# A change to a kernel

A Trainium2 kernel in Tile. Each change is traced through the code before it is run; then its result is given, and at the end why.

## The inputs

From the reference program:

~~~python
D_MODEL = 1024
BATCH = 1
SEQ = 1024
DEPTH = 2
HEAD_DIM = 64
N_HEADS_TOTAL = D_MODEL // HEAD_DIM
N_MEM_HEADS = 4
N_MIX_HEADS = N_HEADS_TOTAL - N_MEM_HEADS
D_MIX = N_MIX_HEADS * HEAD_DIM
D_MEMQ = N_MEM_HEADS * HEAD_DIM
MEM_TOKENS = 256
D_FF = 2816
CONV_WIDTH = 3
ROPE_THETA = 10000.0
Q_BLOCK = 128
DILATED_BRANCHES = ((128, 1), (512, 4), (2048, 16))
N_MIXERS = 2
N_A_LAYERS = (DEPTH + 1) // 2
N_B_LAYERS = DEPTH // 2
FOX_IN = 3 * D_MIX + N_MIX_HEADS + D_MEMQ
DIL_IN = 3 * D_MIX + D_MEMQ
NORM_EPS = 1e-6
NEG = -1e30
kernel_name = 'hybrid_fox_dilated_memory_convffn'
_drawn_inputs = setup_inputs
def setup_inputs(seed: int = 0) -> dict:
    key = jax.random.key(seed)
    ks = jax.random.split(key, 16)
    f32 = jnp.float32
    nrm = lambda k, shape, scale: jax.random.normal(k, shape, f32) * scale
    forget_bias_init = 3.0
    return {
        'x': nrm(ks[0], (BATCH, SEQ, D_MODEL), 1.0),
        'mem': nrm(ks[1], (BATCH, MEM_TOKENS, D_MODEL), 1.0),
        'norm_mix': 1.0 + nrm(ks[2], (DEPTH, D_MODEL), 0.1),
        'norm_mem': 1.0 + nrm(ks[3], (DEPTH, D_MODEL), 0.1),
        'norm_ffn': 1.0 + nrm(ks[4], (DEPTH, D_MODEL), 0.1),
        'w_in_fox': nrm(ks[5], (N_A_LAYERS, D_MODEL, FOX_IN), D_MODEL ** -0.5),
        'b_forget': forget_bias_init + nrm(ks[6], (N_A_LAYERS, N_MIX_HEADS), 0.5),
        'w_in_dil': nrm(ks[7], (N_B_LAYERS, D_MODEL, DIL_IN), D_MODEL ** -0.5),
        'w_mem_kv': nrm(ks[8], (DEPTH, D_MODEL, 2 * D_MEMQ), D_MODEL ** -0.5),
        'w_out': nrm(ks[9], (DEPTH, D_MODEL, D_MODEL), D_MODEL ** -0.5),
        'w_up': nrm(ks[10], (DEPTH, D_MODEL, 2 * D_FF), D_MODEL ** -0.5),
        'conv_w': nrm(ks[11], (DEPTH, CONV_WIDTH, 2 * D_FF), CONV_WIDTH ** -0.5),
        'conv_b': nrm(ks[12], (DEPTH, 2 * D_FF), 0.02),
        'w_down': nrm(ks[13], (DEPTH, D_FF, D_MODEL), D_FF ** -0.5),
        'norm_final': 1.0 + nrm(ks[14], (D_MODEL,), 0.1),
    }
def setup_inputs(seed=0):
    import zlib
    import numpy as np
    out = dict(_drawn_inputs(seed))
    spreads = {}
    factors = {'norm_mem': 4.923, 'conv_b': 2.773}
    for name, (base, spread) in spreads.items():
        noise = np.random.default_rng([zlib.crc32(name.encode()), seed]).standard_normal(out[name].shape)
        drawn = base * np.exp(spread * noise) if base else spread * noise
        out[name] = __import__('jax').numpy.asarray(drawn.astype(out[name].dtype))
    for name, factor in factors.items():
        out[name] = (out[name] * factor).astype(out[name].dtype)
    return out
~~~

## The kernel

This version passes the check below.

~~~python
import itertools
import concourse.bass as bass
from concourse import mybir
from concourse._compat import with_exitstack
F32 = mybir.dt.float32
R32 = mybir.dt.float32r
BF16 = mybir.dt.bfloat16
AF = mybir.ActivationFunctionType
ALU = mybir.AluOpType
AX = mybir.AxisListType
P = 128
T = 1024
KD = 8
NT = T // P
HT = 512
MT = 256
NMIX = 12
NPAIR = NMIX // 2
FFC = 22
GROUPS = [4, 4, 4, 4, 2, 4]
EPS = 1e-6
WC = 512
BIG = 3.0e38
@with_exitstack
def trunk(ctx, tc, a, out):
    nc = tc.nc
    sb = ctx.enter_context(tc.tile_pool(name="sb", bufs=1))
    pp = ctx.enter_context(tc.tile_pool(name="ps", bufs=1, space=bass.MemoryType.PSUM))
    dram = ctx.enter_context(tc.tile_pool(name="dram", bufs=1, space=bass.MemoryType.DRAM))
    def big(name, dt=R32):
        return sb.tile([P, 8, 2 * P], dt, tag="v", name=name, bufs=3)
    def qk(name, dt=R32):
        return sb.tile([P, T], dt, tag="qk", name=name, bufs=10)
    def ptt(name, shape, dt=R32):
        return sb.tile(shape, dt, tag="pt", name=name, bufs=6)
    def yt(name):
        return sb.tile([P, T], F32, tag="P", name=name, bufs=3)
    def tab(name):
        return sb.tile([P, T], F32, tag="tab", name=name, bufs=3)
    def sqt(name, dt=F32):
        return sb.tile([P, HT], dt, tag="sq", name=name, bufs=5)
    def small(name, w=4, tag="m", bufs=8):
        return sb.tile([P, w], F32, tag=tag, name=name, bufs=bufs)
    NB = {"s": 3, "p": 2, "tp": 2, "o": 1}
    def bank(tag, name="bk"):
        return pp.tile([P, HT], F32, tag=tag, name=name, bufs=NB[tag])
    def psp():
        return bank("p")
    rot = {}
    def bank_of(key, tags):
        rot[key] = rot.get(key, -1) + 1
        return bank(tags[rot[key] % len(tags)])
    ident = sb.tile([P, P], F32, name="ident")
    ones = sb.tile([P, P], F32, name="ones")
    identb = sb.tile([P, P], BF16, name="identb")
    trim = sb.tile([P, P], BF16, name="trim")
    gains = sb.tile([P, 7, KD], F32, name="gains")
    mhalf = sb.tile([P, 4], F32, name="mhalf")
    zero = sb.tile([P, MT], BF16, name="zero")
    nc.vector.memset(ones, 1.0)
    nc.vector.memset(mhalf, -0.5)
    nc.vector.memset(zero, 0.0)
    nc.scalar.dma_start(gains, a["gains"])
    nc.scalar.dma_start(ident, a["c_ident"])
    nc.scalar.dma_start(identb, a["c_identb"])
    nc.scalar.dma_start(trim, a["c_trim"])
    o_scr = [[dram.tile([P, T], F32, name=f"oscr{l}_{c}") for c in range(KD)] for l in range(2)]
    h_scr = [[dram.tile([P, HT], F32, name=f"hscr{c}_{h}") for h in range(2)] for c in range(KD)]
    c_scr = dram.tile([NMIX, T], F32, name="cscr")
    def move(dst, src):
        nc.sync.dma_start(dst.bitcast(F32) if dst.dtype == R32 else dst,
                          src.bitcast(F32) if src.dtype == R32 else src)
    def load_w(src, cols=1024):
        hi = sb.tile([P, 1024], R32, tag="whi", name="whi", bufs=3)
        lo = sb.tile([P, 1024], R32, tag="wlo", name="wlo", bufs=3)
        if len(src.shape) == 3:
            src = src.rearrange("p k n -> p (k n)")
        for c0 in range(0, cols, WC):
            w = slice(c0, min(cols, c0 + WC))
            n = w.stop - w.start
            raw = sb.tile([P, WC], F32, tag="wraw", name="wraw", bufs=4)
            nc.sync.dma_start(raw[:, :n], src[:, w])
            nc.scalar.copy(hi[:, w], raw[:, :n])
            nc.gpsimd.tensor_tensor(lo[:, w], raw[:, :n], hi[:, w].bitcast(F32), op=ALU.subtract)
        return hi, lo
    def x_tiles(half):
        return (sb.tile([P, KD, HT], R32, tag=f"xh{half}", name=f"xh{half}"),
                sb.tile([P, KD, HT], R32, tag=f"xl{half}", name=f"xl{half}"))
    def norm_rb(acc, psum, n=4):
        return list(norm_stages(acc, psum, n))[-1]
    def norm_stages(acc, psum, n=4):
        st = psum()
        for t in range(n):
            nc.tensor.matmul(st[:, t:t + 1], lhsT=acc[:, t * P:(t + 1) * P], rhs=ones[:, 0:1], start=True, stop=True)
        ms = small("nms")
        nc.vector.tensor_scalar(ms[:, :n], st[:, :n], 1.0 / T, EPS, op0=ALU.mult, op1=ALU.add)
        rs = small("nrs")
        nc.gpsimd.tensor_tensor(rs[:, :n], ms[:, :n], mhalf[:, :n], op=ALU.pow)
        dg = sqt("dg").rearrange("p (n q) -> p n q", n=4)
        nc.vector.tensor_tensor(dg[:, :n, :], ident.unsqueeze(1).to_broadcast([P, n, P]),
                                rs[:, :n].unsqueeze(2).to_broadcast([P, n, P]), op=ALU.mult)
        yield None
        rb = psum()
        nc.tensor.matmul(rb[:, :n * P], lhsT=ones, rhs=dg[:, :n, :], start=True, stop=True)
        yield rb
    def square_acc(acc, h, first, sq=None):
        w = h.shape[-1]
        if first:
            nc.scalar.activation(acc[:, :w], h, AF.Square)
            return
        sq = (sq or sqt)("sq")
        nc.scalar.activation(sq[:, :w], h, AF.Square)
        nc.vector.tensor_tensor(acc[:, :w], acc[:, :w], sq[:, :w], op=ALU.add)
    def norm_split(h_k, rb, gi, hi, lo):
        for k in range(KD):
            w = h_k(k).shape[-1]
            xn = sqt("xn")
            nc.vector.scalar_tensor_tensor(xn[:, :w], h_k(k), gains[:, gi, k:k + 1], rb[:, :w],
                                           op0=ALU.mult, op1=ALU.mult)
            nc.scalar.copy(hi(k), xn[:, :w])
            eng = nc.gpsimd if k % 2 else nc.vector
            eng.tensor_tensor(lo(k), xn[:, :w], hi(k).bitcast(F32), op=ALU.subtract)
    def mm3g(ps, whi, wlo, xhi, xlo, nk, cost=0):
        for k in range(nk):
            nc.tensor.matmul(ps, lhsT=whi(k), rhs=xhi(k), start=(k == 0), stop=False)
            nc.tensor.matmul(ps, lhsT=whi(k), rhs=xlo(k), start=False, stop=False)
            nc.tensor.matmul(ps, lhsT=wlo(k), rhs=xhi(k), start=False, stop=(k == nk - 1))
            yield 3 * cost
    def run(g):
        for _ in g:
            pass
    def mm3(*args):
        run(mm3g(*args))
    def cols(w, n=P):
        return lambda k: w[:, k * n:(k + 1) * n]
    def put_v(dst, ps):
        s = ps.rearrange("p (h d) -> p h d", h=2)
        f = dst.rearrange("p h (s d) -> p (h s) d", s=2)
        dh = f[:, 0::3, :]
        nc.scalar.copy(dh, s)
        nc.vector.tensor_tensor(f[:, 1:3, :], s, dh.bitcast(F32), op=ALU.subtract)
    X = [None, None]
    O = {}
    H = {}
    PART = {}
    KORD = list(range(NPAIR - 2)) + [NPAIR, NPAIR + 1, NPAIR - 2, NPAIR - 1]
    def h_tiles(half):
        if half == 0:
            t = [big("h0", F32).rearrange("p a b -> p (a b)").rearrange("p (n t) -> p n t", n=4) for _ in range(2)]
            H[0] = lambda n: t[n // 4][:, n % 4, :]
        else:
            t = big("h1", F32).rearrange("p a b -> p (a b)").rearrange("p (n t) -> p n t", n=4)
            u = [yt("h1").rearrange("p (n t) -> p n t", n=2) for _ in range(2)]
            H[1] = lambda n: t[:, n, :] if n < 4 else u[n // 2 - 2][:, n % 2, :]
    def load_h(l, n, half, dst=None):
        nc.sync.dma_start((dst or H[half])(n), a["xT"][:, n, half * HT:half * HT + HT] if l == 0 else h_scr[n][half])
    def load_o(l, half, cs):
        if (l, half) not in O:
            O[l, half] = x_tiles(half)
        oh, ol = O[l, half]
        for c in cs:
            raw = sqt("oraw")
            nc.sync.dma_start(raw, o_scr[l][c][:, half * HT:half * HT + HT])
            nc.scalar.copy(oh[:, c, :], raw)
            nc.gpsimd.tensor_tensor(ol[:, c, :], raw, oh[:, c, :].bitcast(F32), op=ALU.subtract)
    def residual(ps, n, half, src=None):
        nc.vector.tensor_tensor(H[half](n), (src or H[half])(n), ps, op=ALU.add)
    def x_split(half, rb, gi):
        X[half] = x_tiles(half)
        xh, xl = X[half]
        norm_split(H[half], rb, gi, lambda k: xh[:, k, :], lambda k: xl[:, k, :])
    def out_final(l, half, acc, psum):
        oh, ol = O[l, half]
        c = NPAIR - 1
        hi, lo = load_w(a["wol"][l])
        for n in range(KD):
            ps = psum(n)
            mm3(ps, lambda k: cols(hi)(n), lambda k: cols(lo)(n), lambda k: oh[:, c, :], lambda k: ol[:, c, :], 1)
            residual(ps, n, half, PART[l] if half else None)
            square_acc(acc, H[half](n), n == 0)
            yield n
    def attention_phase(l):
        with tc.manual_schedule(engines={mybir.EngineType.PE}):
            if l == 0:
                z = small("z", NT * NMIX, "z", 1).rearrange("p (t h) -> p t h", t=NT)
                bfb = small("bfb", NMIX, "bfb", 1)
                nc.scalar.dma_start(bfb, a["bf"])
            vts = {}
            def proj_v(g):
                wf = (l == 0 and g == 0)
                n = 268 if wf else 256
                kb = 3 if wf else 4
                hl, tiles = [], []
                def half_of(half):
                    if half == 0:
                        if wf:
                            hl.extend(load_w(a["wvf"][:, 3 * i:min(3 * i + 3, KD), :], cols=n * min(3, KD - 3 * i))
                                      for i in range(3))
                        else:
                            hl.extend(load_w(a[f"wv{l}"][g, i]) for i in range(2))
                        tiles.extend(big("vt").rearrange("p t (h d) -> p t h d", h=2) for _ in range(2))
                        vts[2 * g], vts[2 * g + 1] = tiles
                    xh, xl = X[half]
                    for tt in range(4):
                        t = 4 * half + tt
                        ts_ = slice(tt * P, tt * P + P)
                        ps = psp()
                        yield from mm3g(ps[:, :n], lambda k: xh[:, k, ts_], lambda k: xl[:, k, ts_],
                                        lambda k: hl[k // kb][0][:, (k % kb) * n:(k % kb) * n + n],
                                        lambda k: hl[k // kb][1][:, (k % kb) * n:(k % kb) * n + n], KD, 113)
                        if wf:
                            nc.vector.tensor_tensor(z[:, t, :], ps[:, 256:268], bfb, op=ALU.add)
                        for pr in range(2):
                            put_v(tiles[pr][:, t, :, :], ps[:, pr * P:(pr + 1) * P])
                return half_of(0), half_of(1)
            def proj_fm(hl, half, rope):
                hi, lo = hl
                hs = slice(half * HT, half * HT + HT)
                xh, xl = X[half]
                ps = psp()
                yield from mm3g(ps, cols(hi), cols(lo), lambda k: xh[:, k, :], lambda k: xl[:, k, :], KD, 216)
                if not rope:
                    return ps, nc.vector
                q, qs = sqt("ropeq"), sqt("ropeqs")
                for b in range(4):
                    nc.scalar.copy(qs[32 * b:32 * b + 32, :], ps[32 * (b ^ 1):32 * (b ^ 1) + 32, :])
                nc.vector.tensor_tensor(q, ps, ropec[:, hs], op=ALU.mult)
                nc.gpsimd.tensor_tensor(qs, qs, ropes[:, hs], op=ALU.mult)
                nc.vector.tensor_tensor(q, q, qs, op=ALU.add)
                return q, nc.gpsimd
            def proj_q(wi, half, dst, rope):
                if half == 0:
                    dst["w" + str(wi)] = load_w(a[f"wq{l}"][wi])
                    dst["q"] = qk("qa"), qk("qb")
                src, eng = yield from proj_fm(dst["w" + str(wi)], half, rope)
                hs = slice(half * HT, half * HT + HT)
                for i, t in enumerate(dst["q"]):
                    r, o = slice(64 * i, 64 * i + 64), slice(64 - 64 * i, 128 - 64 * i)
                    nc.scalar.copy(t[r, hs], src[r, :])
                    eng.tensor_tensor(t[o, hs], src[r, :], t[r, hs].bitcast(F32), op=ALU.subtract)
            def proj_k(wi, half, dst, rope):
                if half == 0:
                    dst["w" + str(wi)] = load_w(a[f"wq{l}"][wi])
                    dst["k"], dst["kl"] = (qk("ka"), qk("kb")), qk("kl")
                src, eng = yield from proj_fm(dst["w" + str(wi)], half, rope)
                hs = slice(half * HT, half * HT + HT)
                for i, t in enumerate(dst["k"]):
                    r, o = slice(64 * i, 64 * i + 64), slice(64 - 64 * i, 128 - 64 * i)
                    nc.scalar.copy(t[r, hs], src[r, :])
                    move(t[o, hs], t[r, hs])
                    eng.tensor_tensor(dst["kl"][r, hs], src[r, :], t[r, hs].bitcast(F32), op=ALU.subtract)
            ops = {p: {} for p in range(NPAIR)}
            def proj_qk(p, half):
                yield from proj_q(2 + 2 * p, half, ops[p], l == 1)
                yield from proj_k(3 + 2 * p, half, ops[p], l == 1)
            def scores(y, m, qst, q2, kst, k2, i, nk, bias, tri):
                qs = slice(i * P, (i + 1) * P)
                npc = (nk + HT - 1) // HT
                for pc in range(npc):
                    c0, c1 = pc * HT, min(nk, pc * HT + HT)
                    s = bank("s")
                    mask = tri and pc == npc - 1
                    sw = s[:, :c1 - c0]
                    nc.tensor.matmul(sw, lhsT=qst[:, qs], rhs=kst[:, c0:c1], start=True, stop=False)
                    nc.tensor.matmul(sw, lhsT=q2[:, qs], rhs=k2[:, c0:c1], start=False, stop=not mask)
                    if mask:
                        nc.tensor.matmul(s[:, c1 - c0 - P:c1 - c0], lhsT=identb, rhs=trim, start=False, stop=True)
                    nc.vector.tensor_tensor_reduce(
                        out=y[:, c0:c1], in0=sw, in1=bias(c0, c1), scale=-0.125,
                        scalar=BIG if pc == 0 else m[:, pc - 1:pc],
                        op0=ALU.add, op1=ALU.min, accum_out=m[:, pc:pc + 1])
                nc.scalar.activation(y[:, :nk], y[:, :nk], AF.Exp, bias=m[:, npc - 1:npc], scale=-1.0,
                                     accum_out=m[:, 2:3])
                nc.vector.reciprocal(m[:, 3:4], m[:, 2:3])
                nc.vector.tensor_scalar(y[:, :nk], y[:, :nk], m[:, 3:4], None, op0=ALU.mult)
            def transpose_p(y, j0, nj, ph, pl):
                tp = bank("tp").rearrange("p (j q) -> p j q", j=4)
                for jj in range(nj):
                    j = j0 + jj
                    nc.tensor.transpose(tp[:, jj, :], y[:, j * P:(j + 1) * P], ident)
                nc.scalar.copy(ph, tp[:, :nj, :])
                nc.vector.tensor_tensor(pl, tp[:, :nj, :], ph.bitcast(F32), op=ALU.subtract)
            def fold(o, odd, c, half):
                rows = slice(64, 128) if odd else slice(0, 64)
                other = slice(0, 64) if odd else slice(64, 128)
                t = sqt("fold")
                nc.scalar.copy(t[rows, :], o[other, :])
                nc.vector.tensor_tensor(t[rows, :], o[rows, :], t[rows, :], op=ALU.add)
                if c == NPAIR - 1:
                    oh, ol = O[l, half]
                    nc.scalar.copy(oh[rows, c, :], t[rows, :])
                    nc.vector.tensor_tensor(ol[rows, c, :], t[rows, :], oh[rows, c, :].bitcast(F32), op=ALU.subtract)
                    return
                nc.sync.dma_start(o_scr[l][c][rows, half * HT:half * HT + HT], t[rows, :])
            def new_m():
                return small("m")
            def mem_kv(kms, vm):
                mh = [ptt(f"mh{i}", [P, 4, MT]) for i in range(2)]
                ml = [ptt(f"ml{i}", [P, 4, MT]) for i in range(2)]
                macc = sqt("macc")
                mT = [yt(f"mT{i}").rearrange("p (k t) -> p k t", k=4) for i in range(2)]
                for i in range(2):
                    nc.sync.dma_start(mT[i], a["memT"][:, 4 * i:4 * i + 4, :])
                for k in range(KD):
                    square_acc(macc, mT[k // 4][:, k % 4, :], k == 0)
                rb = norm_rb(macc, psp, 2)
                mhk, mlk = (lambda k: mh[k // 4][:, k % 4, :]), (lambda k: ml[k // 4][:, k % 4, :])
                norm_split(lambda k: mT[k // 4][:, k % 4, :], rb, 3 * l + 1, mhk, mlk)
                for c in range(2):
                    hi, lo = load_w(a["wkm"][l, c])
                    ps = psp()
                    mm3(ps[:, :MT], cols(hi), cols(lo), mhk, mlk, KD)
                    t = sqt("kmn", R32).rearrange("p (x t) -> p x t", x=2)
                    nc.scalar.copy(t[:, 0, :], ps[:, :MT])
                    nc.vector.tensor_tensor(t[:, 1, :], ps[:, :MT], t[:, 0, :].bitcast(F32), op=ALU.subtract)
                    for half in range(2):
                        src = t[half * 64:half * 64 + 64, :, :]
                        move(kms[c][0:64, :, half, :], src)
                        move(kms[c][64:128, :, half, :], src)
                hl = [load_w(a["wvm"][l, i]) for i in range(2)]
                for t in range(2):
                    ps = psp()
                    ts_ = slice(t * P, (t + 1) * P)
                    mm3(ps[:, :256], lambda k: mhk(k)[:, ts_], lambda k: mlk(k)[:, ts_],
                        lambda k: cols(hl[k // 4][0], 256)(k % 4), lambda k: cols(hl[k // 4][1], 256)(k % 4), KD)
                    for pr in range(2):
                        put_v(vm[:, t, 2 * pr:2 * pr + 2, :], ps[:, pr * P:(pr + 1) * P])
            def x_norm(half):
                hs = slice(half * HT, half * HT + HT)
                acc = sqt("xacc")
                xs = []
                for k in range(0, KD, 2):
                    t = yt("xT") if half and k < 4 else ptt("xT", [P, T], F32)
                    t = t.rearrange("p (k t) -> p k t", k=2)
                    xs.append(t)
                    for kk in range(2):
                        nc.sync.dma_start(t[:, kk, :], a["xT"][:, k + kk, hs])
                        square_acc(acc, t[:, kk, :], k + kk == 0,
                                   lambda name: sb.tile([P, HT], F32, tag="v", name=name, bufs=3))
                rb = norm_rb(acc, psp)
                X[half] = x_tiles(half)
                xh, xl = X[half]
                norm_split(lambda k: xs[k // 2][:, k % 2, :], rb, 0, lambda k: xh[:, k, :], lambda k: xl[:, k, :])
            def mem_attn(qms, kms, vm):
                st = {}
                seq = [(c, hh, i) for c in range(2) for hh in range(2) for i in range(NT)]
                D = 2
                for s in range(len(seq) + D + 1):
                    if s < len(seq):
                        c, hh, i = seq[s]
                        y, m = sqt("ym"), new_m()
                        q, km = qms[c][hh], kms[c]
                        scores(y, m, q, q, km[:, 0, hh, :], km[:, 1, hh, :], i, MT, lambda c0, c1: zero, False)
                        st[s] = y
                    b = s - D - 1
                    if b >= 0 and seq[b][2] % 2 == 1:
                        c, hh, i = seq[b]
                        if i % 4 == 1:
                            st["o"] = bank("o")
                        q0 = (i // 2 % 2) * MT
                        pt = st.pop(("pt", b // 2))
                        for j in range(2):
                            for x in range(2):
                                nc.tensor.matmul(st["o"][:, q0:q0 + MT], lhsT=vm[:, j, 2 * c + hh, :],
                                                 rhs=pt[:, x, j, :], start=(j == 0 and x == 0), stop=(j == 1 and x == 1))
                        if i % 4 == 3:
                            fold(st["o"], hh == 1, NPAIR + c, i // 4)
                    b = s - D
                    if 0 <= b < len(seq):
                        i = seq[b][2]
                        if i % 2 == 0:
                            st["pt", b // 2] = ptt("ptm", [P, 2, 2, MT])
                        pt = st["pt", b // 2]
                        iw = slice((i % 2) * P, (i % 2 + 1) * P)
                        transpose_p(st.pop(b), 0, 2, pt[:, 0, :, iw], pt[:, 1, :, iw])
                    yield 0
            def early_o(half):
                load_o(l, half, KORD[:-2])
                return
                yield
            def out_part(half):
                load_o(l, half, KORD[-2:-1])
                oh, ol = O[l, half]
                if half == 0:
                    h_tiles(0)
                    dst = H[0]
                else:
                    hp = [qk("hp", F32).rearrange("p (n t) -> p n t", n=2) for _ in range(4)]
                    dst = PART[l] = lambda n: hp[n // 2][:, n % 2, :]
                for n in range(KD):
                    load_h(l, n, half, dst)
                for n in range(KD):
                    hi, lo = load_w(a["wo"][l, n])
                    ps = psp()
                    yield from mm3g(ps, lambda k: cols(hi)(KORD[k]), lambda k: cols(lo)(KORD[k]),
                                    lambda k: oh[:, KORD[k], :], lambda k: ol[:, KORD[k], :], KD - 1, 216)
                    nc.vector.tensor_tensor(dst(n), dst(n), ps, op=ALU.add)
            def out_last():
                acc = sqt("acc")
                for n in out_final(l, 0, acc, lambda n: psp()):
                    yield 648
                g = norm_stages(acc, psp)
                while True:
                    yield None
                    rb = next(g)
                    if rb is not None:
                        break
                x_split(0, rb, 3 * l + 2)
            def forget():
                cu = yt("cu")
                nc.scalar.dma_start(cu, a["c_cum"])
                w = NT * NMIX
                zf = z.rearrange("p t h -> p (t h)")
                e = [sqt(f"fz{i}")[:, :w] for i in range(4)]
                nc.vector.scalar_tensor_tensor(e[0], zf, -1.0, zf, op0=ALU.mult, op1=ALU.max)
                nc.scalar.activation(e[0], e[0], AF.Exp, scale=-1.0)
                nc.vector.tensor_scalar(e[1], e[0], 1.0, None, op0=ALU.add)
                nc.vector.tensor_scalar(e[2], e[1], -1.0, None, op0=ALU.add)
                nc.vector.tensor_tensor(e[0], e[0], e[2], op=ALU.subtract)
                nc.vector.reciprocal(e[2], e[1])
                nc.vector.tensor_tensor(e[0], e[0], e[2], op=ALU.mult)
                nc.scalar.activation(e[1], e[1], AF.Ln)
                nc.vector.tensor_tensor(e[0], e[0], e[1], op=ALU.add)
                lf = e[3]
                nc.vector.scalar_tensor_tensor(lf, zf, 0.0, e[0], op0=ALU.min, op1=ALU.subtract)
                yield None
                crow = yt("crow")
                for half in range(2):
                    ps = psp()
                    nt = 4 * half + 4
                    for t in range(nt):
                        c0 = max(t * P - half * HT, 0)
                        g0 = half * HT + c0 - t * P
                        nc.tensor.matmul(ps[:NMIX, c0:HT], lhsT=lf[:, t * NMIX:(t + 1) * NMIX],
                                         rhs=cu[:, g0:g0 + HT - c0], start=(t == 0), stop=(t == nt - 1))
                    nc.scalar.copy(crow[:NMIX, half * HT:half * HT + HT], ps[:NMIX, :])
                nc.sync.dma_start(c_scr, crow[:NMIX, :])
            class Fill:
                def __init__(self):
                    self.q, self.now, self.credit, self.rate = [], 0, 0.0, 0.0
                def add(self, gen, cst, dl, early=-1000, name=None):
                    self.q.append([gen, cst, dl, early, name])
                def at(self, now):
                    self.now, cum, self.rate = now, 0.0, 0.0
                    for it in self.q:
                        if it[3] > now:
                            break
                        cum += it[1]
                        self.rate = max(self.rate, cum / max(it[2] - now, 0.5))
                    self.credit = min(self.credit, 0.0)
                def go(self, frac):
                    self.credit += self.rate * frac
                    while self.credit > 0 and self.q and self.q[0][3] <= self.now:
                        self.step()
                def step(self):
                    cst = next(self.q[0][0], None)
                    if cst is None:
                        self.q.pop(0)
                    else:
                        self.credit -= cst
                        self.q[0][1] -= cst
                def need(self, name):
                    while any(it[4] == name for it in self.q):
                        self.step()
                def drain(self):
                    while self.q:
                        self.step()
            qmd = [{}, {}]
            for half in range(2):
                if l == 0:
                    x_norm(half)
                for c in range(2):
                    run(proj_q(c, half, qmd[c], False))
            qms = [d["q"] for d in qmd]
            vk = big("vk").rearrange("p a b -> p (a b)")
            kms = [k.rearrange("p (x h t) -> p x h t", x=2, h=2) for k in (vk[:, T:], qk("km"))]
            vm = vk[:, :T].rearrange("p (t h d) -> p t h d", t=2, h=4)
            mem_kv(kms, vm)
            if l == 1:
                ropec, ropes, toep = tab("ropec"), tab("ropes"), tab("toep")
                nc.sync.dma_start(ropec, a["c_ropec"])
                nc.sync.dma_start(ropes, a["c_ropes"])
                nc.sync.dma_start(toep, a["c_toep"])
            fill = Fill()
            QK, V, OP = 48 * 216, 96 * 113, 168 * 216
            v0 = proj_v(0)
            if l == 0:
                f = forget()
                fill.add(v0[0], V, 0)
                fill.add(v0[1], V, 0)
                fill.add(f, 0, 0)
                fill.add(proj_qk(0, 0), QK, 0)
                fill.add(f, 0, 0)
                fill.add(proj_qk(0, 1), QK, 0)
            else:
                fill.add(proj_qk(0, 0), QK, 0)
                fill.add(proj_qk(0, 1), QK, 0)
                fill.add(v0[0], V, 0)
                fill.add(v0[1], V, 6, name=("vb", 0))
            for s, _ in enumerate(mem_attn(qms, kms, vm)):
                fill.at(s - 32 - 3)
                fill.go(1.0)
            while len(fill.q) > l:
                fill.step()
            for p in range(1, NPAIR):
                g = p // 2
                v = proj_v(g) if p % 2 == 0 else None
                fill.add(proj_qk(p, 0), QK, 16 * p - (1.5, 2.5)[l], 16 * p - 16, ("a", p))
                fill.add(proj_qk(p, 1), QK, 16 * p + (2.5, 1.5)[l], 16 * p - 16, ("b", p))
                if p == NPAIR - 1:
                    fill.q.insert(-1, [early_o(0), 0, 200, -1000, None])
                if v:
                    fill.add(v[0], V, 16 * p + 2, 16 * p - 13, ("va", p))
                    fill.add(v[1], V, 16 * p + 6, 16 * p - 13, ("vb", p))
            fill.add(early_o(1), 0, 200)
            fill.add(out_part(0), OP, 94, 83, "o0")
            fill.add(out_part(1), OP, 104, 84, "o1")
            seq = [(p, hh, i) for p in range(NPAIR) for hh in range(2) for i in range(NT)]
            st = {}
            D = 2
            def emit_s(s):
                p, hh, i = seq[s]
                qst, kst, kl = ops[p]["q"], ops[p]["k"], ops[p]["kl"]
                if i == 0 and l == 0:
                    cb = tab("cb")
                    nc.sync.dma_start(cb, c_scr[2 * p + hh:2 * p + hh + 1, :].to_broadcast([P, T]))
                    st["cb"] = cb
                if l == 0:
                    cb = st["cb"]
                    bias = lambda c0, c1: cb[:, c0:c1]
                else:
                    bias = lambda c0, c1: toep[:, (7 - i) * P + c0:(7 - i) * P + c1]
                y, m = yt("y"), new_m()
                rows = slice(64 * hh, 64 * hh + 64)
                scores(y, m, qst[hh], qst[hh][rows, :], kst[hh], kl[rows, :], i, (i + 1) * P, bias, l == 0)
                st["y", s] = y
            def emit_t(s):
                p, hh, i = seq[s]
                y = st.pop(("y", s))
                iw = slice((i % 2) * P, (i % 2 + 1) * P)
                for jb in range(i // 4 + 1):
                    key = ("pt", s // 2, jb)
                    if key not in st:
                        st[key] = (ptt("pth", [P, 4, MT]), ptt("ptl", [P, 4, MT]))
                    ph, pl = st[key]
                    nj = min(4, i + 1 - 4 * jb)
                    transpose_p(y, 4 * jb, nj, ph[:, :nj, iw], pl[:, :nj, iw])
            def emit_pv(s):
                p, hh, i = seq[s]
                qq = i // 2
                if qq % 2 == 0:
                    st["o"] = bank("o")
                o = st["o"]
                q0 = (qq % 2) * MT
                for j in range(i + 1):
                    off = P if j == i else 0
                    for x in range(2):
                        nc.tensor.matmul(o[:, q0 + off:q0 + MT], lhsT=vts[p][:, j, hh, :],
                                         rhs=st["pt", s // 2, j // 4][x][:, j % 4, off:MT],
                                         start=(j == 0 and x == 0), stop=(j == i and x == 1))
                if qq % 2 == 1:
                    fold(o, hh == 1, p, qq // 2)
            last = out_last()
            LAST = len(seq) - 5 + D + 1
            for s in range(len(seq) + D + 1):
                if s < len(seq):
                    p, i = s // 16, s % 16
                    if i in (0, 4):
                        fill.need(("ab"[i // 4], p))
                    fill.at(s)
                    emit_s(s)
                else:
                    fill.at(s)
                b = s - D - 1
                if b % 2 == 1:
                    fill.go(.6)
                    if b >= 0:
                        if b % 16 in (1, 5):
                            fill.need(("v" + "ab"[b % 16 // 4], b // 16))
                        emit_pv(b)
                    if s == LAST:
                        fill.need("o0")
                        while next(last, None) is not None:
                            fill.step()
                    fill.go(.1)
                else:
                    fill.go(.5)
                if 0 <= s - D < len(seq):
                    emit_t(s - D)
                if s in (LAST + 2, LAST + 3):
                    next(last, None)
                fill.go(0.30 if b % 2 == 1 else 0.50)
            fill.drain()
    def ffn_phase(l):
        UP = ["s", "tp", "s", "tp", "s"]
        DN = ["p", "p", "o"]
        ALL = ["p", "p", "o", "s", "tp", "s", "tp", "s"]
        cw = small("cw", 2 * FFC * 4, "cw", 1).rearrange("p (c j) -> p c j", j=4)
        nc.sync.dma_start(cw, a["cw"][:, l])
        def normed(half, acc, gi):
            x_split(half, norm_rb(acc, psp), gi)
        h_tiles(1)
        acc = sqt("acc")
        run(out_final(l, 1, acc, lambda n: bank_of("all", ALL)))
        normed(1, acc, 3 * l + 2)
        up_st = {}
        def up_half(ci, half):
            if half == 0:
                t = tab("gate") if ci % 2 else qk("val", F32)
                up_st[ci] = load_w(a["wu"][l, ci]) + (t, small("edge", 2, "edge", 4))
            hi, lo, t, e = up_st[ci]
            w = lambda i: cw[:, ci, i:i + 1]
            ps = bank_of("up", UP)
            xh, xl = X[half]
            mm3(ps, cols(hi), cols(lo), lambda k: xh[:, k, :], lambda k: xl[:, k, :], KD)
            o = half * HT
            nc.scalar.activation(t[:, o:o + HT], ps, AF.Identity, bias=w(3), scale=w(2))
            for d in (1, 2):
                nc.vector.scalar_tensor_tensor(t[:, o + d:o + HT], ps[:, :HT - d], w(2 - d), t[:, o + d:o + HT],
                                               op0=ALU.mult, op1=ALU.add)
            if half == 0:
                nc.vector.tensor_copy(e, ps[:, HT - 2:])
            else:
                for d in (1, 2):
                    nc.vector.scalar_tensor_tensor(t[:, o:o + d], e[:, 2 - d:], w(2 - d), t[:, o:o + d],
                                                   op0=ALU.mult, op1=ALU.add)
        def gate(j):
            v, g = up_st.pop(2 * j)[2], up_st.pop(2 * j + 1)[2]
            nc.scalar.activation(g, g, AF.Silu)
            nc.gpsimd.tensor_tensor(v, v, g, op=ALU.mult)
            gh = qk("gh")
            gl = ptt("gl", [P, T])
            nc.scalar.copy(gh, v)
            nc.vector.tensor_tensor(gl, v, gh.bitcast(F32), op=ALU.subtract)
            return gh, gl
        def up(j):
            todo = [(2 * j + s, half) for s in range(2) for half in range(2)]
            if j == 0:
                todo = [(0, 0), (1, 0), (2, 0), (0, 1), (1, 1)]
            elif j == 1:
                todo = [(2, 1), (3, 0), (3, 1)]
            for ci, half in todo:
                up_half(ci, half)
            return gate(j)
        base = [sum(GROUPS[:i]) for i in range(len(GROUPS))]
        def down(gi, gt, last):
            G = GROUPS[gi]
            nb = 8 // G
            ws = {}
            def w_of(n, half):
                b = n // nb
                if (b, half) not in ws:
                    ws[b, half] = load_w(a["wd"][l, base[gi] + b])
                hi, lo = ws[b, half]
                o0 = (n % nb) * G
                return (lambda k: cols(hi)(o0 + k)), (lambda k: cols(lo)(o0 + k))
            def one(n, half):
                hs = slice(half * HT, half * HT + HT)
                ps = bank_of("all", ALL) if last else bank_of("dn", DN)
                whi, wlo = w_of(n, half if last else 0)
                mm3(ps, whi, wlo, lambda k: gt[k][0][:, hs], lambda k: gt[k][1][:, hs], G)
                residual(ps, n, half)
            if not last:
                for n in range(KD):
                    for half in range(2):
                        one(n, half)
                return
            for half in range(2):
                hs = slice(half * HT, half * HT + HT)
                acc = sqt("acc")
                for n in range(KD):
                    one(n, half)
                    square_acc(acc, H[half](n), n == 0)
                    if l == 0:
                        nc.sync.dma_start(h_scr[n][half], H[half](n))
                if l == 0:
                    normed(half, acc, 3)
                    continue
                rb = norm_rb(acc, psp)
                for k in range(KD):
                    nc.vector.scalar_tensor_tensor(H[half](k), H[half](k), gains[:, 6, k:k + 1], rb,
                                                   op0=ALU.mult, op1=ALU.mult)
                    nc.sync.dma_start(out[:, k, hs], H[half](k))
        gts, j = [], 0
        for gi, G in enumerate(GROUPS):
            gts.append([])
            for x in range(G):
                gts[gi].append(up(j))
                j += 1
                if gi and x == (G - 1 if gi == len(GROUPS) - 1 else 0):
                    down(gi - 1, gts[gi - 1], False)
        down(len(GROUPS) - 1, gts[-1], True)
    for l in range(2):
        attention_phase(l)
        ffn_phase(l)
def _layouts(i):
    import ml_dtypes
    import numpy as np
    f = {k: np.asarray(v) for k, v in i.items()}
    c = lambda v: np.ascontiguousarray(v)
    def fm(w, n):
        return w.reshape(KD, P, n, P).transpose(2, 1, 0, 3).reshape(n, P, KD * P)
    def nat(w):
        n = w.shape[1]
        return w.reshape(2, 4, P, n).transpose(0, 2, 1, 3).reshape(2, P, 4 * n)
    r = {}
    r["xT"] = c(f["x"][0].T.reshape(KD, P, T).transpose(1, 0, 2))
    r["memT"] = c(f["mem"][0].T.reshape(KD, P, MT).transpose(1, 0, 2))
    for l, w in ((0, f["w_in_fox"][0]), (1, f["w_in_dil"][0])):
        q, k, v, qm = w[:, 0:768], w[:, 768:1536], w[:, 1536:2304], w[:, -256:]
        qc, kc, mc = fm(q, 6), fm(k, 6), fm(qm, 2)
        r[f"wq{l}"] = c(np.concatenate([mc] + [x[p:p + 1] for p in range(6) for x in (qc, kc)], 0))
        r[f"wv{l}"] = c(np.stack([nat(v[:, g * 256:(g + 1) * 256]) for g in range(3)], 0))
        if l == 0:
            wvf = np.concatenate([v[:, :256], w[:, 2304:2316]], 1)
            r["wvf"] = c(wvf.reshape(KD, P, 268).transpose(1, 0, 2))
    r["bf"] = c(np.broadcast_to(f["b_forget"][0][None, :], (P, NMIX)))
    kv = f["w_mem_kv"]
    r["wkm"] = c(np.stack([fm(kv[l][:, :256], 2) for l in range(2)], 0))
    r["wvm"] = c(np.stack([nat(kv[l][:, 256:]) for l in range(2)], 0))
    r["wo"] = c(np.stack([fm(f["w_out"][l], 8) for l in range(2)], 0))
    lp = NPAIR - 1
    r["wol"] = c(f["w_out"][:, lp * P:(lp + 1) * P, :])
    wu = np.stack([fm(f["w_up"][l], 2 * FFC) for l in range(2)], 0)
    r["wu"] = c(wu.reshape(2, 2, FFC, P, KD * P).transpose(0, 2, 1, 3, 4).reshape(2, 2 * FFC, P, KD * P))
    wd = []
    for l in range(2):
        w, base, row = f["w_down"][l], 0, []
        for G in GROUPS:
            nb = 8 // G
            blk = w[base * P:(base + G) * P].reshape(G, P, 8 // nb, nb, P).transpose(2, 1, 3, 0, 4)
            row.append(blk.reshape(8 // nb, P, KD * P))
            base += G
        wd.append(np.concatenate(row, 0))
    r["wd"] = c(np.stack(wd, 0))
    cwb = np.concatenate([f["conv_w"], f["conv_b"][:, None, :]], 1)
    r["cw"] = c(cwb.reshape(2, 4, 2, FFC, P).transpose(4, 0, 3, 2, 1).reshape(P, 2, 2 * FFC, 4))
    gs = [f["norm_mix"][0], f["norm_mem"][0], f["norm_ffn"][0], f["norm_mix"][1], f["norm_mem"][1], f["norm_ffn"][1],
          f["norm_final"]]
    r["gains"] = c(np.stack(gs, 0).reshape(7, KD, P).transpose(2, 0, 1))
    r["c_ident"] = np.eye(P, dtype=np.float32)
    r["c_identb"] = np.eye(P).astype(ml_dtypes.bfloat16)
    qi, ki = np.arange(P)[:, None], np.arange(P)[None, :]
    r["c_trim"] = np.where(ki > qi, -1e30, 0.0).astype(ml_dtypes.bfloat16)
    r["c_cum"] = np.where(np.arange(T)[None, :] >= qi, -8.0, 0.0).astype(np.float32)
    inv = (np.float32(1.0) / np.power(np.float32(10000.0), np.arange(0, 64, 2, dtype=np.float32) / np.float32(64)))
    ang = np.arange(T, dtype=np.float32)[:, None] * inv.astype(np.float32)[None, :]
    cs, sn = np.cos(ang).astype(np.float32).T, np.sin(ang).astype(np.float32).T
    r["c_ropec"] = c(np.concatenate([cs] * 4, 0))
    r["c_ropes"] = c(np.concatenate([-sn, sn, -sn, sn], 0))
    d = ((7 - np.arange(8))[None, :, None] * P + qi[:, :, None] - np.arange(P)[None, None, :]).reshape(P, T)
    n = np.zeros(d.shape)
    for win, dil in ((128, 1), (512, 4), (2048, 16)):
        n += (d >= 0) & (d % dil == 0) & (d <= win)
    r["c_toep"] = np.where(n > 0, 8.0 * np.log(np.maximum(n, 1)), -1e30).astype(np.float32)
    return r
def kernel(**inputs):
    import numpy as np
    import concourse.bacc as bacc
    import concourse.tile as tile
    from concourse.bass_utils import run_bass_kernel_spmd
    nc = bacc.Bacc("TRN2", target_bir_lowering=False, num_devices=1, dynamic_dma_scratch_size=1024)
    arrays, args = {}, {}
    for name, v in _layouts(inputs).items():
        arrays[f"in_{name}"] = v
        args[name] = nc.dram_tensor(f"in_{name}", v.shape, mybir.dt.from_np(v.dtype), kind="ExternalInput").ap()
    out = nc.dram_tensor("out_0", (P, KD, T), F32, kind="ExternalOutput").ap()
    with tile.TileContext(nc) as tc:
        trunk(tc, args, out)
    r = run_bass_kernel_spmd(nc, [arrays], core_ids=[0])
    got = r.results[0]["out_0"]
    return np.ascontiguousarray(got.transpose(1, 0, 2).reshape(T, T).T)[None]
~~~

## The check

Each version is built for the chip and then run in the instruction-level simulator with its race detector on. The run must end, and the outputs must be finite and agree with the reference within bounds. A version can fail by a data race, a semaphore race, a deadlock, NaN or inf, wrong values, a read of memory that it has not written, or a refusal by the build. The simulator fills memory that was never written with NaN and refuses most reads of bytes that still belong to an earlier tile. Tile gives a tile its slot at its first write; tiles of one tag take their slots in the order in which the code first writes them, while other ready work may be reordered; a deadlock over slots is found when the kernel is built.

## Change 1, to the kernel above

~~~diff
--- before.py
+++ after.py
@@ -34,11 +34,11 @@
     def ptt(name, shape, dt=R32):
         return sb.tile(shape, dt, tag="pt", name=name, bufs=6)
     def yt(name):
-        return sb.tile([P, T], F32, tag="P", name=name, bufs=3)
+        return sb.tile([P, T], F32, tag="P", name=name, bufs=4)
     def tab(name):
         return sb.tile([P, T], F32, tag="tab", name=name, bufs=3)
     def sqt(name, dt=F32):
-        return sb.tile([P, HT], dt, tag="sq", name=name, bufs=5)
+        return sb.tile([P, HT], dt, tag="sq", name=name, bufs=3)
     def small(name, w=4, tag="m", bufs=8):
         return sb.tile([P, w], F32, tag=tag, name=name, bufs=bufs)
     NB = {"s": 3, "p": 2, "tp": 2, "o": 1}
@@ -154,15 +154,16 @@
             H[1] = lambda n: t[:, n, :] if n < 4 else u[n // 2 - 2][:, n % 2, :]
     def load_h(l, n, half, dst=None):
         nc.sync.dma_start((dst or H[half])(n), a["xT"][:, n, half * HT:half * HT + HT] if l == 0 else h_scr[n][half])
-    def load_o(l, half, cs):
-        if (l, half) not in O:
-            O[l, half] = x_tiles(half)
-        oh, ol = O[l, half]
-        for c in cs:
+    def load_o(l, half):
+        if (l, half) in O:
+            return O[l, half]
+        oh, ol = O[l, half] = x_tiles(half)
+        for c in KORD[:-1]:
             raw = sqt("oraw")
             nc.sync.dma_start(raw, o_scr[l][c][:, half * HT:half * HT + HT])
             nc.scalar.copy(oh[:, c, :], raw)
             nc.gpsimd.tensor_tensor(ol[:, c, :], raw, oh[:, c, :].bitcast(F32), op=ALU.subtract)
+        return oh, ol
     def residual(ps, n, half, src=None):
         nc.vector.tensor_tensor(H[half](n), (src or H[half])(n), ps, op=ALU.add)
     def x_split(half, rb, gi):
@@ -287,7 +288,7 @@
                 nc.scalar.copy(t[rows, :], o[other, :])
                 nc.vector.tensor_tensor(t[rows, :], o[rows, :], t[rows, :], op=ALU.add)
                 if c == NPAIR - 1:
-                    oh, ol = O[l, half]
+                    oh, ol = load_o(l, half)
                     nc.scalar.copy(oh[rows, c, :], t[rows, :])
                     nc.vector.tensor_tensor(ol[rows, c, :], t[rows, :], oh[rows, c, :].bitcast(F32), op=ALU.subtract)
                     return
@@ -374,13 +375,8 @@
                         iw = slice((i % 2) * P, (i % 2 + 1) * P)
                         transpose_p(st.pop(b), 0, 2, pt[:, 0, :, iw], pt[:, 1, :, iw])
                     yield 0
-            def early_o(half):
-                load_o(l, half, KORD[:-2])
-                return
-                yield
             def out_part(half):
-                load_o(l, half, KORD[-2:-1])
-                oh, ol = O[l, half]
+                oh, ol = load_o(l, half)
                 if half == 0:
                     h_tiles(0)
                     dst = H[0]
@@ -507,12 +503,9 @@
                 v = proj_v(g) if p % 2 == 0 else None
                 fill.add(proj_qk(p, 0), QK, 16 * p - (1.5, 2.5)[l], 16 * p - 16, ("a", p))
                 fill.add(proj_qk(p, 1), QK, 16 * p + (2.5, 1.5)[l], 16 * p - 16, ("b", p))
-                if p == NPAIR - 1:
-                    fill.q.insert(-1, [early_o(0), 0, 200, -1000, None])
                 if v:
                     fill.add(v[0], V, 16 * p + 2, 16 * p - 13, ("va", p))
                     fill.add(v[1], V, 16 * p + 6, 16 * p - 13, ("vb", p))
-            fill.add(early_o(1), 0, 200)
             fill.add(out_part(0), OP, 94, 83, "o0")
             fill.add(out_part(1), OP, 104, 84, "o1")
             seq = [(p, hh, i) for p in range(NPAIR) for hh in range(2) for i in range(NT)]
~~~

### Trace

1. Hunks in order.
- `yt`: tag "P", [128,1024] F32, bufs 3 to 4.
- `sqt`: tag "sq", [128,512], bufs 5 to 3.
- `load_o`: loses its `cs` argument, loads all of `KORD[:-1]` once, returns `oh, ol`. It touches tags xh0/xl0/xh1/xl1, "sq" and `o_scr`.
- `fold`: for c == 5 it calls `load_o(l, half)` after writing `t`.
- `early_o` is removed; `out_part` calls the full `load_o`.
- The two `early_o` entries leave the fill queue.

2. Space. A P slot is 4096 bytes per partition, an sq slot 2048. The change is +4096 − 2·2048 = 0, so the total is that of the passing version.

3. Names and callers. `load_o(` is called in `fold` and `out_part`, both with two arguments. `out_final` and `out_last` read `O[l, half]` directly, so O must be set by then. `KORD` = 0,1,2,3,6,7,4,5, so `KORD[:-1]` = 0,1,2,3,6,7,4: seven chunks, the union of the two former slices. Chunk 5 is written by `fold`.

4. Is every chunk written to `o_scr` before `load_o` is emitted? Chunks 6 and 7 come from `mem_attn`, earlier. Pair 4 occupies seq 64..79; its last fold is at b=79, emitted at s=82. The earliest `load_o(0)` is from `out_part(0)`, whose `early` is 83, or from the pair-5 fold at b=83, s=86. Both follow s=82, and Tile tracks the DRAM dependency.

5. May xh0/xl0 be taken then? Readers of X[0] are the v and q/k projections. `fill.need(("a",5))` runs at s=80 and `need(("b",5))` at s=84; the queue is FIFO, so `out_part(0)` follows both. For half 1, the first `load_o(1)` is the fold at b=87, s=90, after the last reader `proj_qk(5,1)`. On the in-order PE all of the old tile's reads precede the new tile's reads, so there is no cycle.

6. In `fold`, `t` stays live over seven `oraw` tiles. With three slots, t holds one and two serve oraw. Each oraw is freed by its scalar copy and its gpsimd subtract, neither of which needs t. If a rotation wanted t's slot, the copies of t into oh[rows,5,:] need only oh and could run ahead, since other ready work may be reordered. Rows and column 5 are disjoint from the loaded columns.

7. Three slots in `mem_attn`, D=2. At step s=10: y10 is written, y9 and y8 are live, y7 was transposed at step 9. That is three. On a fold step, t is a fourth: it waits for y(s−2). PE order in a step is scores, PV, transposes; the transposes of y(s−2) wait on neither t nor the o bank being reopened (the next `bank("o")` is two steps later). So t gets y(s−2)'s slot, DMAs out, and y(s+1) follows. Scores(s+1) only fills an "s" bank, of which there are three. It advances.

8. Does `forget` with four `fz` tiles deadlock? First writes are e0, e1, e2, lf. e[1] is last read by the add and e[2] by the multiply, both before lf is written, so three at once suffice alone. But after mem step s, y(s) and y(s−1) hold two slots. e0 takes the third. e1 waits for the transposes of y(s−1) in step s+1, e2 for those of y(s) in step s+2. PE reaches them if nothing before waits on e or on y(s+1): scores(s+1) and scores(s+2) use two of three s banks; a fold at s+1 would block only the o bank opened at s+3; a fold at s precedes e0 in tag order. The o bank is thus clear.

9. The second half of `forget` has matmuls reading lf; were they in PE order before step s+2, it would hang. Rates: QK = 48·216 = 10368, V = 96·113 = 10848, total 42432 over 35 steps, 1212 per step. The first half falls near step 18; `proj_qk(0, 0)` lies between and takes about 8.6 steps. So step s+2 comes well ahead. Afterwards lf holds one slot and two remain: y(k) takes y(k−2)'s slot at step k, after its transposes; with a fold, t takes y(k−1)'s at step k+1 and y(k+1) follows t. Scores run ahead by at most two banks. It still advances.

10. Layer 1 rope in `mem_attn`: `ropeqs` then `ropeq` are first written after step s. qs takes the third slot, q waits for y(s−1) at step s+1. The next projection is about 4.3 steps long and uses the other "p" bank, so PE reaches that transpose. In the main loop y has tag "P", so sq has only rope's pair and folds there.

11. The tail. LAST = 96−5+3 = 94; emit_pv(91) folds pair 5 half 0, hh 1, then `need("o0")` and `out_final`. O[l,0] was set by s=86, O[l,1] by s=90, so `out_part(1)` adds no oraw here. sq holds acc and one square, two. At s=96 `norm_stages` reads acc and writes dg; at s=97 rb is issued and xn tiles rotate. The fold at s=98 comes after that. Peak is three, each freed by work earlier on PE.

12. Elsewhere: `mem_kv` needs macc plus one sq, then dg, xn, kmn; `x_norm` squares go to tag "v"; the ffn needs acc plus one sq, then dg, xn. None of them exceeds three. The fourth P slot only relaxes waits.

13. Removing zero-cost entries with deadline 200 changes neither the order of projections nor the cost sums. Sums use the same operands in the same `KORD` order, so values are unchanged.

14. Weighing: the riskiest point is the sq tag at 3 while `forget` overlaps `mem_attn`; `fill.add(proj_qk(0, 0), QK, 0)` between the two `f` entries closes it by spacing. The riskiest new access is `load_o` within `fold`, closed by `fill.need(("ab"[i // 4], p))` at s=84. The forecast is a pass; the residue of doubt is a slot deadlock.

Verdict before the run: it passes the check (chance of passing: 88 in 100).

### Result

The version passed the check.

## Why change 1 passed

A near version deadlocked:

~~~text
DeadlockException: Deadlock detected!
Tile cw_17674 (needed by I-17675, InstDMACopy from kernel.py::599) is waiting for a slot of tag 'cw' (without tag= or offset=, a tile's tag is its name) of pool 'sb' (bufs=1); all of that tag's slots are held by cw_6428.
Tile whi_1784 (needed by I-1788, InstTensorCopy from kernel.py::83) is waiting for a slot of tag 'whi' (without tag= or offset=, a tile's tag is its name) of pool 'sb' (bufs=3); all of that tag's slots are held by whi_1234, whi_1360, whi_1688.
[cut]
~~~

From that version to this one (the hunks that bear on the fault; 4 others are left out):

~~~diff
--- before.py
+++ after.py
@@ -345,5 +346,5 @@
                 st = {}
                 seq = [(c, hh, i) for c in range(2) for hh in range(2) for i in range(NT)]
-                D = 3
+                D = 2
                 for s in range(len(seq) + D + 1):
                     if s < len(seq):
~~~

The tightest place is tag "sq" at `bufs=3` during layer 0's `mem_attn`. `forget` leaves `lf` in one slot until its second part, which is emitted after `proj_qk(0, 0)`, so the `ym` tiles and `fold` share two.

At a fold step f, tag order is y(f), then t. With y(f−1) and y(f) in the two slots, t needs y(f−1) transposed. The o bank has one buffer, and the PV of step f+2 reopens it, so that PV waits on t. Within a step PE runs scores, PV, then transposes. With `D = 2`, y(f−1) is transposed at step f+1, before that PV.

With the near version's `D = 3` it is transposed at step f+2, behind that PV: PV waits for t, t for y(f−1), y(f−1) for PE. Recounting `Fill` puts `forget` after step 17 and the next `D = 3` fold at step 19: t needs y18, whose transposes follow the PV of step 21.

The rules are first-write slot order and the code's PE order. The printed message names only later waiters. `whi_1784` is likely pair 1's k weight, and the holders `whi_1234` and `whi_1360` likely pair 0's, which places the jam no later than the pair 0 projections. The "sq" pair is not in the printed part. The main loop's own `D` comes later.

On a chip. No chip run of this version is shown, and a pass in the simulator leaves that open.

The trace in hindsight. The forecast was right. Step 9 decided it: after `forget`, "lf holds one slot and two remain", and t takes y(k−1)'s slot at step k+1. That is the margin `D = 2` gives and `D = 3` loses.

Step 10 is false in "sq has only rope's pair and folds there": `oraw`, `acc`, `dg` and `xn` also use that tag in the tail, as steps 6 and 11 say. Its "about 4.3 steps" is layer 0's rate: in layer 1 the last entry has deadline 6, so the rate is about 42432/41, or 1035 per step, and a projection of 5184 takes about 5 steps, which is harmless. Step 3 is loose in naming `out_last`, which reads `O[l, half]` only through `out_final`.

Step 14 credits the spacing by `proj_qk(0, 0)`. The spacing keeps the `lf` matmuls after the transposes, but it also keeps `lf` in its slot; `D = 2` makes two slots enough. Step 9's "near step 18" recounts to after step 17, harmless.

The result settles the slot doubt for the build. No step rested on left-out lines.

To carry over. When a tag's `bufs` is cut under a software pipeline, count the slots left beside any long-lived tile of that tag, and check on the in-order PE that the transpose freeing the next slot comes before the PV that waits for the fold.
